# A change to a kernel

A Trainium2 kernel in raw Bass. Each change is traced through the code before it is run; then its result is given, and at the end why.

## The inputs

From the reference program:

~~~python
D_MODEL = 1024
BATCH = 1
SEQ = 1024
DEPTH = 1
NORM_EPS = 1e-6
RWKV_HEAD = 64
RWKV_HEADS = 8
RWKV_DIM = RWKV_HEADS * RWKV_HEAD
DECAY_LORA = 64
ICLR_LORA = 64
GATE_LORA = 160
GN_EPS = 64e-5
MLA_HEADS = 8
Q_LORA = 256
KV_LORA = 128
NOPE_DIM = 64
ROPE_DIM = 32
V_DIM = 64
ROPE_THETA = 10000.0
Q_BLOCK = 128
D_FF = 4 * D_MODEL
RWKV_SIZES = (RWKV_DIM, RWKV_DIM, RWKV_DIM, DECAY_LORA, ICLR_LORA, GATE_LORA)
RWKV_COLS = 3 * RWKV_DIM + DECAY_LORA + ICLR_LORA + GATE_LORA
IN_SIZES = (RWKV_COLS, Q_LORA, KV_LORA, ROPE_DIM, D_MODEL, D_MODEL)
IN_COLS = RWKV_COLS + Q_LORA + KV_LORA + ROPE_DIM + 2 * D_MODEL
kernel_name = 'hybrid_rwkv7_mla_gated_block'
_drawn_inputs = setup_inputs
def setup_inputs(seed: int = 0) -> dict:
    key = jax.random.key(seed)
    ks = jax.random.split(key, 32)
    f32 = jnp.float32
    L = DEPTH
    def nrm(k, shape, scale):
        return jax.random.normal(k, shape, f32) * scale
    def gain(k, shape):
        return 1.0 + 0.05 * jax.random.normal(k, shape, f32)
    return {
        'x': jax.random.normal(ks[0], (BATCH, SEQ, D_MODEL), f32),
        'positions': jnp.broadcast_to(jnp.arange(SEQ, dtype=jnp.int32)[None, :], (BATCH, SEQ)),
        'norm_mix': gain(ks[1], (L, D_MODEL)),
        'w_in': nrm(ks[2], (L, D_MODEL, IN_COLS), D_MODEL ** -0.5),
        'mu_shift': jax.random.uniform(ks[3], (L, RWKV_COLS), f32, 0.0, 1.0),
        'w0': jax.random.uniform(ks[4], (L, RWKV_DIM), f32, -6.0, 1.0),
        'w_up': nrm(ks[5], (L, DECAY_LORA, RWKV_DIM), 0.5 * DECAY_LORA ** -0.5),
        'a0': nrm(ks[6], (L, RWKV_DIM), 0.5),
        'a_up': nrm(ks[7], (L, ICLR_LORA, RWKV_DIM), 0.5 * ICLR_LORA ** -0.5),
        'g_up': nrm(ks[8], (L, GATE_LORA, RWKV_DIM), GATE_LORA ** -0.5),
        'k_k': 0.85 + 0.05 * jax.random.normal(ks[9], (L, RWKV_DIM), f32),
        'k_a': gain(ks[10], (L, RWKV_DIM)),
        'r_k': nrm(ks[11], (L, RWKV_HEADS, RWKV_HEAD), 0.1),
        'ln_w': gain(ks[12], (L, RWKV_DIM)),
        'ln_b': nrm(ks[13], (L, RWKV_DIM), 0.02),
        'w_o_rwkv': nrm(ks[14], (L, RWKV_DIM, D_MODEL), RWKV_DIM ** -0.5),
        'q_norm': gain(ks[15], (L, Q_LORA)),
        'w_uq': nrm(ks[16], (L, Q_LORA, MLA_HEADS * (NOPE_DIM + ROPE_DIM)), Q_LORA ** -0.5),
        'kv_norm': gain(ks[17], (L, KV_LORA)),
        'w_ukv': nrm(ks[18], (L, KV_LORA, MLA_HEADS * (NOPE_DIM + V_DIM)), KV_LORA ** -0.5),
        'w_o_mla': nrm(ks[19], (L, MLA_HEADS * V_DIM, D_MODEL), (MLA_HEADS * V_DIM) ** -0.5),
        'w_out': nrm(ks[20], (L, D_MODEL, D_MODEL), D_MODEL ** -0.5),
        'norm_ffn': gain(ks[21], (L, D_MODEL)),
        'w_ff_up': nrm(ks[22], (L, D_MODEL, D_FF), D_MODEL ** -0.5),
        'w_ff_down': nrm(ks[23], (L, D_FF, D_MODEL), D_FF ** -0.5),
        'norm_final': gain(ks[24], (D_MODEL,)),
    }
def setup_inputs(seed=0):
    import zlib
    import numpy as np
    out = dict(_drawn_inputs(seed))
    spreads = {}
    factors = {'w_up': 7.22,
     'k_k': 29.616,
     'k_a': 3.076,
     'ln_w': 17.054,
     'ln_b': 40.959,
     'q_norm': 8.0,
     'kv_norm': 8.0,
     'norm_ffn': 3.563,
     'r_k': 3.512}
    for name, (base, spread) in spreads.items():
        noise = np.random.default_rng([zlib.crc32(name.encode()), seed]).standard_normal(out[name].shape)
        drawn = base * np.exp(spread * noise) if base else spread * noise
        out[name] = jnp.asarray(drawn.astype(out[name].dtype))
    for name, factor in factors.items():
        out[name] = (out[name] * factor).astype(out[name].dtype)
    return out
~~~

## The kernel

This version passes the check below. Parts that the changes do not touch are left out, as marked.

~~~python
import numpy as np
import concourse.bass as bass
from concourse import mybir
from contextlib import ExitStack
F32, F32R, I32 = mybir.dt.float32, mybir.dt.float32r, mybir.dt.int32
ALU = mybir.AluOpType
ACT = mybir.ActivationFunctionType
AXX = mybir.AxisListType.X
P = 128
T, D, FF = 1024, 1024, 4096
NT, KD, NF = T // P, D // P, FF // P
HALF = 512
NH = 8
RH = 64
RD = NH * RH
RC = RD // P
# ... lines 17 to 23 left out
CH = 64
NC = T // CH
BL = 32
# ... lines 27 to 55 left out
    return 6 if c == RC - 1 else 7
TAIL = WINDOWS.index(("z", NRC - 1))
# ... lines 58 to 63 stand in the diff
TABLES = 4
OUTS = [o for g in range(2) for o in
# ... lines 66 to 94 left out
        self.sem, self.base, self.n = sem, 0, 0
# ... lines 96 to 100 left out
        self.outer, self.per = self.base + self.n, per
# ... lines 102 to 107 left out
        self.sem, self.start = sem, start
# ... lines 109 to 153 left out
def program(nc, a, out):
    ctx = ExitStack()
    top = {}
    def place(at_kb, *tensors):
        with ExitStack() as here:
            if at_kb:
                here.enter_context(nc.sbuf_tensor(f"gap{len(top)}", [P, int(at_kb * KB)], F32))
            got = [here.enter_context(nc.sbuf_tensor(n, s, t)) for n, s, t in tensors]
        used = at_kb + sum(int(np.prod(s[1:])) for _, s, _ in tensors) / KB
        top[tensors[0][0]] = used
        assert used <= 207, (tensors[0][0], used)
        return got
    def sem(name):
        return ctx.enter_context(nc.semaphore(name))
    with ctx:
# ... lines 169 to 213 left out
        zdif, zw, iclr, kk, rn, cum, einv, edec, ar, zb = place(
            107.25, ("zdif", [P, T], F32), ("zw", [P, T], F32), ("iclr", [P, T], F32), ("kk", [P, T], F32),
            ("rn", [P, T], F32), ("cum", [P, T], F32), ("einv", [P, T], F32), ("edec", [P, NC, CH + 1], F32),
            ("ar", [P, RC, 2, T], F32), ("zb", [P, RC, NT, 4, CH], F32))
# ... lines 218 to 220 left out
        lcs = rope_t[:].rearrange("p a h j -> p (a h j)")
        lst, = place(203.3125, ("lst", [P, NT * 2 * BL], F32))
# ... lines 223 to 233 stand in the diff
        vT, = place(91, ("vT", [P, NT, RC, P], F32))
        assert top["masked"] <= 91 and top["tt"] <= 139.3125 and top["zdif"] == 203.3125
        mq = (masked[:, 0], masked[:, 1])
        cm3 = cmask[:, 0, 0:3 * CH]
        yin = place(11, ("yin_hi", [P, RC, T], F32R), ("yin_lo", [P, RC, T], F32R))
        oin = place(171.3125, ("oin_hi", [P, RC, T], F32R), ("oin_lo", [P, RC, T], F32R))
        gT, oraw = place(144, ("gT", [P, RC, T], F32)) + place(123.25, ("oraw", [P, RC, T], F32))
        wo_raw, wo_hi, wo_lo = place(107, ("wo_raw", [P, 2, 2, RC, P], F32), ("wo_hi", [P, 2, 2, RC, P], F32R),
                                     ("wo_lo", [P, 2, 2, RC, P], F32R))
        mg = place(75, ("mg_hi", [P, KD, T], F32R)) + place(131, ("mg_lo", [P, KD, T], F32R))
        sgate0, mtmp = place(51, ("sgate0", [P, 2, T], F32)) + place(43, ("mtmp", [P, 2, HALF], F32))
        sgate1, = place(65, ("sgate1", [P, 2, T], F32))
        sg_in, sg_r = place(43, ("sg_in", [P, 2, T], F32)) + place(43, ("sg", [P, 2, T], F32R))
        sgt_in, sgt_r = place(139.3125, ("sgt_in", [P, T], F32)) + place(139.3125, ("sgt", [P, T], F32R))
        bonus_last, = place(163.3125, ("bonus_last", [P, RD], F32))
        sgate = (sgate0, sgate1)
        gup0, gup0_lo = place(203.3125, ("gup0", [P, RD], F32)) + place(203.3125, ("gup0_lo", [P, RD], F32R))
        gup0_hi, gup0_last = place(205.3125, ("gup0_hi", [P, RD - P], F32R)) + place(2.75, ("gup0_last", [P, P], F32R))
        gupt_in, gupt = place(5.25, ("gupt_in", [P, RD], F32)) + place(5.25, ("gupt", [P, RD], F32R))
# ... lines 253 to 279 left out
        for w, at in (("A11", 179), ("A22", 183), ("A12", 59), ("S3", 63), ("S2", 67), ("S1", 187), ("S4", 191)):
# ... lines 281 to 315 left out
        banks = ctx.enter_context(nc.psum_tensor("bank", [P, 8 * 512], F32))
        ps = [banks[:, 512 * i:512 * (i + 1)] for i in range(8)]
# ... lines 318 to 407 left out
        s_tn = sem("naturals_transposed")
        s_nat = sem("naturals_evacuated")
        s_pr = [sem(f"products_head{h}") for h in range(2)]
        s_m = sem("products_masked")
# ... lines 412 to 426 stand in the diff
        s_yc = sem("y_centered")
# ... lines 428 to 435 left out
        s_yt = sem("yT_evacuated")
# ... lines 437 to 492 left out
        def uq_parts(dst, src):
            heads = src.rearrange("p (h q) -> p h q", q=QH)
# ... lines 495 to 502 left out
            return 6 if i == NT - 1 else 7
# ... lines 504 to 510 stand in the diff
            return 4 + 2 * (i % 2) + w
# ... lines 512 to 517 left out
        def own(m):
            return slice(CH * m, CH * m + CH)
        def other(m):
            return slice(CH * (1 - m), CH * (1 - m) + CH)
        with nc.Block() as block:
            @block.sync
            def _(sp):
# ... lines 525 to 529 left out
                for name, rows, w in VROWS[4:]:
                    r0 = VAT[name]
                    src = a["r_k"][0].rearrange("(r q) k -> r (q k)", r=rows) if name == "r_k" else a[name][0].rearrange("(r w) -> r w", w=P)
                    sp.dma_start(vrow[r0:r0 + rows, 0:w], src).then_inc(s_vec, 16)
# ... lines 534 to 541 left out
                def store_chunk(w):
# ... lines 543 to 550 left out
                    elif n == NRC - 1:
                        sp.wait_ge(s_zl, 2)
                        for q in range(TAIL_STORES):
                            for m, src in enumerate((zhigh[q * TW:(q + 1) * TW, w % 2, 1:TQ + 1], zlow[q * TW:(q + 1) * TW, 0:TQ])):
                                sp.dma_start(gt_dram[m, :, q * TQ:(q + 1) * TQ], src.bitcast(F32)).then_inc(s_spg, 16)
                    elif 2 * RC <= n < 3 * RC:
                        sp.wait_ge(s_sh, shifted(w))
                        sp.dma_start(v_dram[n - 2 * RC], zdif[:]).then_inc(s_spv, 16)
# ... lines 559 to 651 left out
                sp.wait_ge(s_ibm, 2 * RC)
# ... lines 653 to 659 stand in the diff
                def load_wo(n, b):
# ... lines 661 to 666 left out
                sp.wait_ge(s_ibd, 2 * RC)
# ... lines 668 to 677 stand in the diff
                    sp.dma_start(sgt_in[r * TW:(r + 1) * TW, :], gt_dram[m]).then_inc(s_gup, 16)
# ... lines 679 to 685 stand in the diff
                sp.wait_ge(s_bv, NT)
# ... lines 687 to 819 left out
            def _(pool):
# ... lines 821 to 906 left out
                nc.gpsimd.memset(tt[:], 0.0).then_inc(s_z0z, 1)
# ... lines 908 to 911 left out
                nc.gpsimd.memset(state[:, 0], 0.0).then_inc(s_st, 1)
# ... lines 913 to 916 left out
                def bonus(i):
                    return bonus_last[:] if i == NT - 1 else bonus_six[:] if i == NT - 2 else bonus_odd[:] if i % 2 else rope_t[:].rearrange("p a h j -> p (a h j)")
                def spread_state(k):
                    pool.wait_ge(s_st, k + 1)
                    if k >= 4:
                        pool.wait_ge(s_ym, (k - 4) // 2 + 1)
                    for h in range(2):
                        r = slice(64 * h, 64 * h + 64)
                        ins = nc.gpsimd.tensor_scalar(statebd[r, k % 4, :, r], state[r, k % 2, :, :], 1.0, 0.0, ALU.mult, ALU.add)
                        if h == 0:
                            pch(pool, ins)
# ... lines 928 to 934 stand in the diff
                        ins = nc.gpsimd.tensor_tensor(heads[own(m)], values, sbon[own(m), i].unsqueeze(3).to_broadcast([CH, RC, 2, RH]),
# ... lines 936 to 940 left out
                    nc.gpsimd.tensor_tensor(bonus(i), bonus(i), lnb[:], ALU.add).then_inc(s_bv, 1)
                    pool.wait_ge(s_bv, i + 1)
                def finish_y(i):
                    y = yc[:, i % 3, :]
                    pool.wait_ge(s_yn, i + 1)
                    pch(pool, nc.gpsimd.tensor_tensor(y, y, lnw[:], ALU.mult))
                    nc.gpsimd.tensor_tensor(y, y, bonus(i), ALU.add).then_inc(s_pn, 1)
                    pool.wait_ge(s_pn, i + 1)
                for i in range(NT):
                    if 1 <= i < NT - 1:
# ... lines 951 to 957 stand in the diff
                        make_bonus(NT - 2)
# ... lines 959 to 975 left out
            def _(act):
# ... lines 977 to 996 left out
                for name, rows, w in VROWS[:4]:
# ... lines 998 to 1003 left out
                    src = a["mu_shift"][0, 0:rows * P] if name == "mu" else a[name][0]
                    act.dma_start(vrow[r0:r0 + rows, 0:w], src.rearrange("(r w) -> r w", w=P)).then_inc(s_vec, 16)
# ... lines 1006 to 1107 left out
                def evac_fill(n, g, bank, func):
                    act.wait_ge(s_cp, NT + 3 + 2 * n + g)
                    act.wait_ge(s_wcl, KD + 2 + n)
                    nc.scalar.activation(fz[:, g * HALF:(g + 1) * HALF], ps[bank][:], func).then_inc(s_ce, 1)
# ... lines 1112 to 1170 left out
                def squash(w):
# ... lines 1172 to 1175 left out
                    else:
                        act.wait_ge(s_sh, shifted(w))
                        cols = slice(0, TQ if w == TAIL else T)
                        nc.scalar.activation(zdif[:, cols], zdif[:, cols], ACT.Sigmoid).then_inc(s_zs, 1)
                        act.wait_ge(s_zs, n - (NRC - 2) + 2)
                        nc.scalar.activation(zhigh[:, w % 2, 1:1 + cols.stop], zdif[:, cols], ACT.Copy).then_inc(s_zh, 1)
# ... lines 1182 to 1211 left out
                def evac_l(c):
                    if c:
                        act.wait_ge(s_ls, 48 * c)
                    for h in range(2):
                        act.wait_ge(s_lm, 2 * c + h + 1)
                        src = ps[6 + h][:].rearrange("p (i s) -> p i s", s=CH)
# ... lines 1218 to 1254 left out
                        if w - r_window(c) == l_step(c):
                            evac_l(c)
# ... lines 1257 to 1291 stand in the diff
                        act.wait_ge(s_ysr, i)
                    nc.scalar.activation(ysq[:], yc[:, i % 3, :], ACT.Square).then_inc(s_ysq, 1)
                def root_y(i):
                    act.wait_ge(s_yv, i + 1)
                    nc.scalar.activation(small[:, 48:56], small[:, 40:48], ACT.Sqrt).then_inc(s_yr, 1)
                def evac_y(i):
                    act.wait_ge(s_ytm, i + 1)
                    nc.scalar.activation(vT[:, i, :, :], ps[yT_bank(i)][:].rearrange("p (c t) -> p c t", t=P), ACT.Copy).then_inc(s_yt, 1)
# ... lines 1300 to 1306 stand in the diff
                        act.wait_ge(s_gup, 64)
                        nc.scalar.activation(gupt_hi[TW:2 * TW, :], gupt_in[TW:2 * TW, :], ACT.Copy).then_inc(s_zh, 1)
                    elif n == 1:
# ... lines 1310 to 1314 left out
                def round_late_sigmoids():
                    act.wait_ge(s_gup, 112)
                    nc.scalar.activation(sgt_r[0:NS3, :], sgt_in[0:NS3, :], ACT.Copy).then_inc(s_zh, 1)
                    act.wait_ge(s_sgl, 16)
                    nc.scalar.activation(sg_r[:], sg_in[:], ACT.Copy).then_inc(s_zh, 1)
# ... lines 1320 to 1351 stand in the diff
                    if i == 1:
# ... lines 1353 to 1444 left out
                def rows_high(i):
                    if i < 4:
                        sl = slice(i * P, (i + 1) * P)
                        for w, raw in ((0, b11r), (1, b21r)):
                            act.wait_ge(*s_hT(2 * i + w + 1))
                            src = kt(ps[tr_bank(i, w)][:])
                            nc.scalar.activation(hT[0][:, 4 * w:4 * w + 4, sl], src, ACT.Copy).then_inc(s_hTh.sem, 1)
                            nc.scalar.activation(raw[:, :, sl], src, ACT.Copy).then_inc(s_raw.sem, 1)
# ... lines 1453 to 1467 left out
                def round_up(n):
                    w, g = UP_ORDER[n]
                    if w == "A22":
                        act.wait_ge(*s_ub[g % 2](16 * (g // 2 + 1)))
                        src = up_b[g % 2][:, 4:8, :]
                    elif w in wsum:
                        act.wait_ge(*s_ws(4 * g + ("S1", "S2", "S3", "S4").index(w) + 1))
                        src = wsum[w][:]
                    else:
                        act.wait_ge(*s_ua[g % 2](16 * (g // 2 + 1)))
                        src = up_a[g % 2][:, 0:4, :] if w == "A11" else up_a[g % 2][:, 4:8, :]
# ... lines 1479 to 1487 left out
                    nc.scalar.activation(split[up_place(w, g)][0][:], src, ACT.Copy).then_inc(s_uph.sem, 1)
# ... lines 1489 to 1493 left out
                def squared(n, dst, src):
                    nc.scalar.activation(dst, src, ACT.Relu).then_inc(s_fr, 1)
# ... lines 1496 to 1619 left out
            def _(dve):
# ... lines 1621 to 1766 left out
                for n, (kind, g, j) in enumerate(OUTS):
                    sl, bank = slice(g * HALF, (g + 1) * HALF), ps[out_bank(n)]
# ... lines 1769 to 1773 left out
                    if kind == "x":
                        if 2 * g + j:
                            dve.wait_ge(s_rs, 2 * g + j)
                        nc.vector.tensor_tensor(rp_cos[:], bank[:], cosT[:, sl], ALU.mult).then_inc(s_qd, 1)
                    elif kind == "rot":
                        nc.vector.tensor_tensor(rp_sin[:], bank[:], sinT[:, sl], ALU.mult).then_inc(s_qd, 1)
                    elif kind == "v":
                        nc.vector.tensor_copy(vm[:, j, :], bank[:]).then_inc(s_qd, 1)
                    else:
                        nc.vector.tensor_copy((qT if kind == "q" else kT)[0:NOPE, 2 * j + 1, sl], bank[NOPE:P, :]).then_inc(s_qd, 1)
# ... lines 1784 to 1923 left out
                def evac_l(c):
                    if c:
                        dve.wait_ge(s_ls, 48 * c)
                    for h in range(2):
                        dve.wait_ge(s_lm, 2 * c + h + 1)
                        src = ps[6 + h][:].rearrange("p (i s) -> p i s", s=CH)
# ... lines 1930 to 1943 left out
                def invert(r0, r1):
# ... lines 1945 to 1947 left out
                    for r in range(r0, r1):
                        cols, rows = r + 1, BL - 1 - r
# ... lines 1950 to 2007 left out
                def mask(i, hs):
                    dve.wait_ge(s_pr[0], 2 * i + hs + 1)
                    dve.wait_ge(s_pr[1], 2 * i + hs + 1)
                    if i >= 3:
                        dve.wait_ge(s_ym, i - 2)
                    both = banks[:, 512:1536].rearrange("p (h q) -> p h q", h=2)[:, :, 0:384]
# ... lines 2014 to 2026 stand in the diff
                    dch(dve, nc.vector.tensor_tensor(grown, grown, state[:, n % 2], ALU.add))
                    if n >= 2:
                        dve.wait_ge(s_sbd, n - 1)
                    nc.vector.tensor_tensor(state[:, (n + 1) % 2], grown, lam[:, :, n:n + 1].to_broadcast([P, RC, RH]),
                                            ALU.mult).then_inc(s_st, 1)
                def y_center(i):
                    dve.wait_ge(s_ym, i + 1)
                    y3 = ps[y_bank(i)][:].rearrange("p (h v) -> p h v", v=RH)
# ... lines 2035 to 2037 left out
                    nc.vector.scalar_tensor_tensor(yc[:, i % 3, :].rearrange("p (h v) -> p h v", v=RH),
                                                   small[:, 32:40].unsqueeze(2).to_broadcast([P, NH, RH]), -1.0 / RH, y3,
                                                   ALU.mult, ALU.add).then_inc(s_yc, 1)
                def y_var(i):
                    dve.wait_ge(s_ysq, i + 1)
                    nc.vector.tensor_reduce(small[:, 56:64], ysq[:].rearrange("p (h v) -> p h v", v=RH), AXX, ALU.add).then_inc(s_ysr, 1)
                    dve.wait_ge(s_ysr, i + 1)
                    nc.vector.tensor_scalar(small[:, 40:48], small[:, 56:64], 1.0 / RH, GN_EPS, ALU.mult, ALU.add).then_inc(s_yv, 1)
                def y_scale(i):
# ... lines 2047 to 2049 left out
                    nc.vector.tensor_tensor(y, y, small[:, 64:72].unsqueeze(2).to_broadcast([P, NH, RH]), ALU.mult).then_inc(s_yn, 1)
                def finish_y(i):
# ... lines 2052 to 2054 left out
                    dch(dve, nc.vector.tensor_tensor(yc[:, i % 3, :], yc[:, i % 3, :], lnw[:], ALU.mult))
                    nc.vector.tensor_tensor(yc[:, i % 3, :], yc[:, i % 3, :], bonus_last[:] if i == NT - 1 else bonus_six[:], ALU.add).then_inc(s_pn, 1)
# ... lines 2057 to 2067 left out
                                                ALU.subtract).then_inc(s_zl, 1)
                dve.wait_ge(s_msk, 1)
# ... lines 2070 to 2094 stand in the diff
                    if 1 <= i < NT - 1:
                        y_center(i - 1)
# ... lines 2097 to 2099 left out
                def y_gated(g, c):
                    dve.wait_ge(s_ge, RC * g + c + 1)
                    dve.wait_ge(s_yt, NT // 2 * (g + 1))
# ... lines 2103 to 2137 left out
                def merge(n, b, loads, m0, between=None, halves=(0, 1), po=None, woh=None):
                    for g in halves:
# ... lines 2140 to 2145 left out
                        banks = 4 * b + 2 * g
# ... lines 2147 to 2460 left out
            def _(pe):
                pe.wait_ge(s_const, 1)
                pe.wait_ge(s_posf, 1)
                nc.tensor.transpose(ps[6][:, 0:NT], posr[0:NT, :], ident[0:NT, 0:NT]).then_inc(s_vt, 1)
                pe.wait_ge(s_vec, 1 + 16 * (len(VROWS) - 1 + TAIL_STORES))
                nc.tensor.transpose(ps[7][:, 0:NV], vrow[0:NV, :], ident[0:NV, 0:NV]).then_inc(s_vt, 1)
# ... lines 2467 to 2476 left out
                def project_c(i, k0=0, k1=KD):
                    if i >= 2 and k0 == 0:
                        pe.wait_ge(s_ce, i - 1)
                    tok = slice(i * P, (i + 1) * P)
# ... lines 2481 to 2489 left out
                def tables():
                    pe.wait_ge(s_tb, 1)
                    for n in range(TABLES):
                        src = (cosn[:].rearrange("p i h j -> p i (h j)"), sinn[:].rearrange("p i h w j -> p i (h w j)"))[n // 2]
# ... lines 2494 to 2523 left out
                def project(n):
                    kind, g, j = OUTS[n]
                    bank = ps[out_bank(n)]
# ... lines 2527 to 2534 left out
                    if kind == "v":
                        tok = slice(j * P, (j + 1) * P)
# ... lines 2537 to 2616 left out
                def fill(bank, g, j0, j1):
                    for j in range(j0, j1):
                        k = j // 3
                        st, mv = ((fw_hi, uT[0]), (fw_lo, uT[0]), (fw_hi, uT[1]))[j % 3]
# ... lines 2621 to 2650 left out
                nc.tensor.transpose(ps[4][0:NT * NH, 0:P], psums[:, 0, :], ident[:]).then_inc(s_rtr, 1)
# ... lines 2652 to 2715 left out
                def l_products(c):
# ... lines 2717 to 2719 left out
                    for i in range(NT):
                        for h, m in ((0, 0), (1, 1), (0, 1), (1, 0)):
                            rows, tok = slice(64 * h, 64 * h + 64), slice(i * P + CH * m, i * P + CH * m + CH)
# ... lines 2723 to 2726 left out
                def inverse_first():
                    pe.wait_ge(s_zz, 16 * 8)
                    pe.wait_ge(*s_bn(1))
                    for n in range(0, NT * NH, 2):
                        for m in range(2):
                            rows = slice(CH * m, CH * m + CH)
# ... lines 2733 to 2737 left out
                def inverse_second():
                    for n in range(0, NT * NH, 2):
# ... lines 2740 to 2742 left out
                        for m in range(2):
                            rows = slice(CH * m, CH * m + CH)
# ... lines 2745 to 2769 left out
                tiles = ((0, 0), (1, 1), (0, 1), (1, 0))
# ... lines 2771 to 2784 stand in the diff
                                                      zb[:, c - 1 + w // 2, i, 2 * m:2 * m + 2, :].rearrange("p s t -> p (s t)"), ident[:])
                    ins.then_inc(s_tn, 1)
                def products(i, hs):
                    if i or hs:
                        pe.wait_ge(s_m, 2 * i + hs)
                    for q in range(2):
                        c = 2 * hs + q
                        for h, m in tiles:
                            rows, tok = slice(64 * h, 64 * h + 64), slice(i * P + CH * m, i * P + CH * m + CH)
                            slot = q * 192 + CH * (1 + m)
                            nc.tensor.matmul(ps[1 + h][other(m), slot:slot + CH], zb[rows, c, i, 1 + m, :], ar[rows, c, 1, tok],
                                             start=True, stop=True)
                        for h, m in tiles:
                            rows, tok = slice(64 * h, 64 * h + 64), slice(i * P + CH * m, i * P + CH * m + CH)
                            slots = ps[1 + h][own(m), q * 192:q * 192 + 3 * CH].rearrange("p (s t) -> p s t", t=CH)[:, 0:2 + m:1 + m, :]
                            ins = nc.tensor.matmul(slots, zb[rows, c, i, 3 * m, :], ar[rows, c, :, tok], start=True, stop=True)
# ... lines 2801 to 2857 stand in the diff
                                                   kb[:, i % 3, c, m, h * RH:(h + 1) * RH],
                                                   vu[:, (i + 1) % 3, m, c * P + h * RH:c * P + (h + 1) * RH], start=True, stop=True)
                    ins.then_inc(s_sm, 1)
                def y_product(i, c0, c1):
# ... lines 2862 to 2872 stand in the diff
                            nc.tensor.matmul(yb[r:r + CH, c * P:(c + 1) * P], ar[:, c, 1, i * P + r:i * P + r + CH],
                                             statebd[:, (2 * i + m) % 4, c, :], start=(c == c0), stop=False, skip_group_check=True)
                    for c in range(c0, c1):
                        for h in range(2):
                            o = slice(c * P + h * RH, c * P + (h + 1) * RH)
                            for m in range(2):
                                ins = nc.tensor.matmul(yb[own(m), o], mq[h][:, i % 3, c, 1 + m, :], vu[:, (i + 1) % 3, m, o],
                                                       start=False, stop=True, skip_group_check=True)
                    if c1 == RC:
                        ins.then_inc(s_ym, 1)
# ... lines 2883 to 2894 stand in the diff
                    ins.then_inc(s_ytm, 1)
                pe.wait_ge(s_v, 16 * RC)
                pe.wait_ge(s_ze, 2 * NW)
                naturals(0, 0)
# ... lines 2899 to 2935 stand in the diff
                pe.wait_ge(s_zl, 4)
                for n in range(2 * RC):
# ... lines 2938 to 2947 left out
                    nc.tensor.matmul(ps[g_bank(n)][:], gupt[0:NS3, c * P:(c + 1) * P], sgt_r[0:NS3, sl],
                                     start=False, stop=True).then_inc(s_gm, 1)
                def branch(b, g, w, slices=range(RC), first=False):
                    src, sl = (yin, oin)[w], slice(g * HALF, (g + 1) * HALF)
# ... lines 2952 to 2965 left out
                for b in range(2):
                    if b == 1:
                        pe.wait_ge(s_yc, NT)
# ... lines 2969 to 2977 left out
                pe.wait_ge(s_yt, NT - 1)
# ... lines 2979 to 2983 left out
                pe.wait_ge(s_yt, NT)
# ... lines 2985 to 3041 left out
                def pair(g, par, n, first, more, rows=None):
# ... lines 3043 to 3046 left out
                    if rows is not None:
                        pe.wait_ge(*s_hTl(rows))
# ... lines 3049 to 3147 left out
~~~

## The check

Each version is built for the chip and then run in the instruction-level simulator with its race detector on. The run must end, and the outputs must be finite and agree with the reference within bounds. A version can fail by a data race, a semaphore race, a deadlock, NaN or inf, wrong values, a read of memory that it has not written, or a refusal by the build. The simulator fills memory that was never written with NaN and refuses most reads of bytes that still belong to an earlier tile.

## Change 1, to the kernel above

~~~diff
--- before.py
+++ after.py
@@ -58,6 +58,7 @@
 TW, TQ = RWKV_COLS % P, T // 4
 TAIL_STORES = P // TW
 C_FIRST = 3
+NATS = 3
 def stored_late(w):
     return sum(2 * TAIL_STORES if m == NRC - 1 else 2 for kind, m in WINDOWS[:w] if kind == "z" and m > 3 * RC)
 G_STORES = stored_late(NW)
@@ -223,11 +224,10 @@
         lp, xs, xprod, zt = place(111.25, ("lp", [P, 2, BL, BL], F32), ("xs", [P, 2, BL, BL], F32), ("xprod", [P, 2, 256], F32),
                                   ("zt", [P, BL, BL], F32))
         tt, zl, xg = place(107.25, ("tt", [P, NT * NH, CH], F32), ("zl", [P, NT * NH, BL], F32), ("xg", [P, NT * NH, BL], F32))
-        (masked, ysq, lnw, lnb, kb, vu, yc, an, tat, statebd, state, wv, bonus_odd, bonus_six) = place(
+        (masked, ysq, lnw, lnb, kb, vu, yc, statebd, state, wv, bonus_odd, bonus_six) = place(
             11, ("masked", [P, 2, 3, RC, 3, CH], F32), ("ysq", [P, RD], F32),
             ("lnw", [P, RD], F32), ("lnb", [P, RD], F32), ("kb", [P, 3, RC, 2, P], F32),
             ("vu", [P, 3, 2, RD], F32), ("yc", [P, 3, RD], F32),
-            ("an", [P, 3, RC, P], F32), ("tat", [P, 2, 2, RC, CH], F32),
             ("statebd", [P, 4, RC, P], F32), ("state", [P, 2, RC, RH], F32),
             ("wv", [P, 2, 256], F32), ("bonus_odd", [P, RD], F32),
             ("bonus_six", [P, RD], F32))
@@ -412,15 +412,13 @@
         s_ibm = sem("inverse_block_products")
         s_iba = sem("inverse_blocks_evacuated_act")
         s_ibd = sem("inverse_blocks_evacuated_dve")
-        s_wm = sem("mv_product")
-        s_we = sem("mv_evacuated")
-        s_twm = sem("solved_mv_product")
-        s_tw = sem("solved_mv_evacuated")
-        s_tam = sem("solved_a_product")
-        s_tat = sem("solved_a_evacuated")
+        s_xm = sem("right_side_product")
+        s_xed = sem("right_side_evacuated_dve")
+        s_xea = sem("right_side_evacuated_act")
         s_sbd = sem("state_block_diagonal")
         s_um = sem("u_product")
-        s_us = sem("u_ready")
+        s_us = sem("u_even_heads_ready")
+        s_ua2 = sem("u_odd_heads_ready")
         s_sm = sem("state_product")
         s_st = sem("state_ready")
         s_ym = sem("y_product")
@@ -504,7 +502,7 @@
         def g_bank(n):
             return (1, 3, 4, 5)[n % 4]
         def yT_bank(i):
-            return 7 if i < NT - 4 else 2 * (i % 2)
+            return 0 if i < NT - 4 else 2 * (i % 2)
         def kt(x):
             return x.rearrange("p (k t) -> p k t", t=P)
         def tr_bank(i, w):
@@ -653,7 +651,7 @@
                 sp.wait_ge(s_gs[0], 16 * stored_gates(NW - 1 - (NW - 1) % 2))
                 sp.wait_ge(s_gs[1], 16 * stored_gates(NW - 1 - NW % 2))
                 load_v(NT // 2, NT)
-                sp.wait_ge(s_tam, 1)
+                sp.wait_ge(s_xm, 1)
                 sp.dma_start(lnw[:], a["ln_w"][0:1, :].partition_broadcast(P)).then_inc(s_ln, 16)
                 sp.dma_start(lnb[:], a["ln_b"][0:1, :].partition_broadcast(P)).then_inc(s_ln, 16)
                 wo_d = [a[n][0].rearrange("(k p) n -> p k n", p=P) for n in ("w_o_rwkv", "w_o_mla")]
@@ -668,10 +666,10 @@
                 sp.dma_start(gup0[:], a["g_up"][0][0:P, :]).then_inc(s_gup, 16)
                 for r in range(3):
                     sp.dma_start(gupt_in[r * TW:(r + 1) * TW, :], a["g_up"][0][P:LORA_G, :]).then_inc(s_gup, 16)
-                sp.wait_ge(s_tam, 2)
+                sp.wait_ge(s_xm, 3)
                 sp.wait_ge(s_zl, 3)
                 sp.dma_start(oraw[:], o_dram[:]).then_inc(s_or, 16)
-                sp.wait_ge(s_nat, RC * NT)
+                sp.wait_ge(s_nat, NATS * NT)
                 sp.wait_ge(s_m, 2 * NT)
                 sp.wait_ge(s_spg, 16 * G_STORES)
                 for r, m in enumerate((0, 0, 1)):
@@ -679,7 +677,7 @@
                 sp.wait_ge(s_ym, NT - 2)
                 sp.wait_ge(s_bv, NT - 2)
                 sp.dma_start(sg_in[:], g_dram[:]).then_inc(s_sgl, 16)
-                sp.wait_ge(s_twm, 2 * NT)
+                sp.wait_ge(s_um, 2 * NT)
                 for b in range(2):
                     load_wo(b, b)
                 sp.wait_ge(s_ym, NT)
@@ -928,7 +926,7 @@
                     ins.then_inc(s_sbd, 1)
                     pool.wait_ge(s_sbd, k)
                 def make_bonus(i):
-                    pool.wait_ge(s_nat, RC * i + 1)
+                    pool.wait_ge(s_nat, NATS * i + 1)
                     heads = bonus(i).rearrange("p (c h v) -> p c h v", h=2, v=RH)
                     for m in range(2):
                         values = vu[own(m), (i + 1) % 3, m, :].rearrange("p (c h v) -> p c h v", h=2, v=RH)
@@ -951,7 +949,7 @@
                         make_bonus(i - 1)
                     spread_state(2 * i + 1)
                     if i == NT - 1:
-                        pool.wait_ge(s_nat, RC * NT)
+                        pool.wait_ge(s_nat, NATS * NT)
                         pool.wait_ge(s_m, 2 * NT)
                         make_bonus(NT - 1)
                     if i == NT - 2:
@@ -1257,35 +1255,28 @@
                 for c in range(RC):
                     inverse_second(c)
                 def nat_evac(i, c):
-                    act.wait_ge(s_tn, RC * i + c + 1)
+                    act.wait_ge(s_tn, NATS * i + (c + 1) // 2 + 1)
                     if i >= 3:
                         act.wait_ge(s_ym, i - 2)
                         act.wait_ge(s_nv, i - 2)
                     if c == 0:
                         for m in range(2):
                             ins = nc.scalar.activation(vu[own(m), (i + 1) % 3, m, :], ps[0][own(m), :], ACT.Copy)
-                    elif c == 2:
-                        ins = nc.scalar.activation(an[:, i % 3], ps[0][:].rearrange("p (c v) -> p c v", v=P), ACT.Copy)
                     else:
                         ins = nc.scalar.activation(kb[:, i % 3, c - 1:c + 1], ps[0][:].rearrange("p (c m v) -> p c m v", m=2, v=P),
                                                    ACT.Copy)
                     ins.then_inc(s_nat, 1)
-                def w_evac(i, hs):
-                    n = 2 * i + hs
-                    act.wait_ge(s_wm, n + 1)
-                    nc.scalar.activation(wv[:, n % 2, :], ps[3][:, 0:256], ACT.Copy).then_inc(s_we, 1)
-                def tw_evac(i, hs):
-                    n = 2 * i + hs
-                    act.wait_ge(s_twm, n + 1)
+                def x_evac(n):
+                    r = own(n % 2)
+                    act.wait_ge(s_xm, n + 1)
+                    nc.scalar.activation(wv[r, 1, :], ps[4][r, 0:256], ACT.Copy).then_inc(s_xea, 1)
+                def u_copy(n):
+                    i, m = n // 2, n % 2
+                    act.wait_ge(s_um, n + 1)
                     if i >= 3:
                         act.wait_ge(s_ym, i - 2)
-                    for m in range(2):
-                        ins = nc.scalar.activation(vu[other(m), (i + 1) % 3, m, hs * 256:(hs + 1) * 256], ps[3][other(m), 256:512], ACT.Copy)
-                    ins.then_inc(s_tw, 1)
-                def tat_evac(i):
-                    act.wait_ge(s_tam, i + 1)
-                    for m, src in enumerate((ps[4][:, 0:256], ps[6][:, 256:512])):
-                        nc.scalar.activation(tat[:, i % 2, m], src.rearrange("p (c t) -> p c t", t=CH), ACT.Copy).then_inc(s_tat, 1)
+                    u = vu[other(m), (i + 1) % 3, m, :].rearrange("p (c h v) -> p c h v", h=2, v=RH)[:, :, 1, :]
+                    nc.scalar.activation(u, ps[6][other(m), 0:256].rearrange("p (c v) -> p c v", v=RH), ACT.Copy).then_inc(s_ua2, 1)
                 def square_y(i):
                     act.wait_ge(s_yc, i + 1)
                     if i:
@@ -1300,7 +1291,7 @@
                 def o_high(c):
                     act.wait_ge(s_or, 16)
                     if c == 0:
-                        act.wait_ge(s_tam, NT)
+                        act.wait_ge(s_m, 2 * NT)
                     nc.scalar.activation(oin[0][:, c, :], oraw[:, c, :], ACT.Copy).then_inc(s_wch, 1)
                 def round_gup(n):
                     if n == 0:
@@ -1320,32 +1311,32 @@
                 nat_evac(0, 0)
                 for i in range(-1, NT):
                     j = i + 1
-                    if 2 <= i < NT - 1:
+                    if i >= 0:
+                        x_evac(2 * i)
+                    if i >= 2:
                         square_y(i - 2)
+                    if i >= 0:
+                        u_copy(2 * i)
+                    if i == NT - 1:
+                        o_high(0)
                     if j < NT:
                         nat_evac(j, 1)
-                        w_evac(j, 0)
+                    if i >= 0:
+                        x_evac(2 * i + 1)
+                    if i >= 2:
+                        root_y(i - 2)
+                    if i >= 0:
+                        u_copy(2 * i + 1)
+                    if j < NT:
+                        nat_evac(j, 3)
+                    if i >= 3:
+                        evac_y(i - 3)
                     if i == NT - 1:
-                        o_high(0)
-                        square_y(i - 2)
                         o_high(1)
                         round_late_sigmoids()
                         o_high(2)
-                    if j < NT:
-                        nat_evac(j, 2)
-                    if i >= 3:
-                        evac_y(i - 3)
-                    if j < NT:
-                        tw_evac(j, 0)
-                    if i >= 2:
-                        root_y(i - 2)
-                    if j < NT:
-                        nat_evac(j, 3)
-                        w_evac(j, 1)
-                        tat_evac(j)
-                        tw_evac(j, 1)
-                        if j + 1 < NT:
-                            nat_evac(j + 1, 0)
+                    if j + 1 < NT:
+                        nat_evac(j + 1, 0)
                     if i == 0:
                         round_gup(0)
                         round_gup(1)
@@ -2014,13 +2005,17 @@
                     nc.vector.tensor_tensor(masked[:, :, i % 3, 2 * hs:2 * hs + 2].rearrange("p h c w t -> p h c (w t)"),
                                             both.rearrange("p h (c q) -> p h c q", c=2),
                                             cm3.unsqueeze(1).unsqueeze(1).to_broadcast([P, 2, 2, 3 * CH]), ALU.mult).then_inc(s_m, 1)
-                def u_add(n):
+                def x_evac(n):
+                    r = own(n % 2)
+                    dve.wait_ge(s_xm, n + 1)
+                    nc.vector.tensor_copy(wv[r, 0, :], ps[3][r, 0:256]).then_inc(s_xed, 1)
+                def u_copy(n):
                     i, m = n // 2, n % 2
                     dve.wait_ge(s_um, n + 1)
-                    dve.wait_ge(s_tw, 2 * (i + 1))
-                    u = vu[other(m), (i + 1) % 3, m, :].rearrange("p (c h v) -> p h c v", h=2, v=RH)
-                    both = banks[other(m), 5 * 512:7 * 512].rearrange("p (h q) -> p h q", h=2)[:, :, 0:256]
-                    nc.vector.tensor_tensor(u, both.rearrange("p h (c v) -> p h c v", v=RH), u, ALU.add).then_inc(s_us, 1)
+                    if i >= 3:
+                        dve.wait_ge(s_ym, i - 2)
+                    u = vu[other(m), (i + 1) % 3, m, :].rearrange("p (c h v) -> p c h v", h=2, v=RH)[:, :, 0, :]
+                    nc.vector.tensor_copy(u, ps[5][other(m), 0:256].rearrange("p (c v) -> p c v", v=RH)).then_inc(s_us, 1)
                 def state_update(n):
                     dve.wait_ge(s_sm, n + 1)
                     grown = ps[5][:, 256:512].rearrange("p (c v) -> p c v", v=RH)
@@ -2070,25 +2065,27 @@
                 for i in range(-1, NT):
                     j = i + 1
                     if i >= 0:
-                        u_add(2 * i)
+                        x_evac(2 * i)
+                        u_copy(2 * i)
                     if j < NT:
                         mask(j, 0)
                     if i >= 0:
                         state_update(2 * i)
+                    if i >= 2:
+                        y_var(i - 2)
+                    if i >= 0:
+                        x_evac(2 * i + 1)
                     if j < NT:
                         mask(j, 1)
+                    if i >= 0:
+                        u_copy(2 * i + 1)
                     if i == NT - 1:
                         o_low(0)
-                    if i >= 0:
-                        u_add(2 * i + 1)
-                    if i >= 2:
-                        y_var(i - 2)
-                    if j < NT and i >= 0:
-                        state_update(2 * i + 1)
-                    if i == NT - 1:
                         o_low(1)
                     if i >= 2:
                         y_scale(i - 2)
+                    if j < NT and i >= 0:
+                        state_update(2 * i + 1)
                     if i == 1:
                         gup_low(0)
                         gup_low(1)
@@ -2771,14 +2768,14 @@
                 def naturals(i, c):
                     tok = slice(i * P, (i + 1) * P)
                     if i or c:
-                        pe.wait_ge(s_nat, RC * i + c)
+                        pe.wait_ge(s_nat, NATS * i + (c + 1) // 2)
+                    if c == 0 and i >= 5:
+                        pe.wait_ge(s_yt, i - 4)
                     if i == NT // 2 and c == 0:
                         pe.wait_ge(s_v, 32 * RC)
                     for w in range(4):
                         if c == 0:
                             ins = nc.tensor.transpose(ps[0][:, w * P:(w + 1) * P], vT[:, i, w, :], ident[:])
-                        elif c == 2:
-                            ins = nc.tensor.transpose(ps[0][:, w * P:(w + 1) * P], ar[:, w, 0, tok], ident[:])
                         else:
                             m = w % 2
                             ins = nc.tensor.transpose(ps[0][:, w * P:(w + 1) * P],
@@ -2801,57 +2798,43 @@
                             if q == 1 and m == 1 - h:
                                 ins.then_inc(s_pr[h], 1)
                 def mv(i, hs):
-                    pe.wait_ge(s_nat, RC * i + 1)
+                    pe.wait_ge(s_nat, NATS * i + 1)
                     pe.wait_ge(s_m, 2 * i + hs + 1)
-                    if i or hs:
-                        pe.wait_ge(s_tw, 2 * i + hs)
+                    if i and hs == 0:
+                        pe.wait_ge(s_xed, 2 * i)
+                        pe.wait_ge(s_xea, 2 * i)
                     for q in range(2):
+                        c = 2 * hs + q
                         for h in range(2):
                             for m in range(2):
-                                rows = slice(CH * m, CH * m + CH)
-                                ins = nc.tensor.matmul(ps[3][rows, (2 * q + h) * RH:(2 * q + h + 1) * RH],
-                                                       mq[h][rows, i % 3, 2 * hs + q, 0, :],
-                                                       vu[rows, (i + 1) % 3, m, (2 * (2 * hs + q) + h) * RH:(2 * (2 * hs + q) + h + 1) * RH],
-                                                       start=True, stop=True)
-                    ins.then_inc(s_wm, 1)
-                def solve_mv(i, hs):
-                    pe.wait_ge(s_we, 2 * i + hs + 1)
-                    for q in range(2):
-                        for h in range(2):
-                            for m in range(2):
-                                rows, v0 = slice(CH * m, CH * m + CH), (2 * q + h) * RH
-                                ins = nc.tensor.matmul(ps[3][other(m), 256 + v0:256 + v0 + RH], tt[rows, 16 * (2 * hs + q) + 2 * i + h, :],
-                                                       wv[rows, (2 * i + hs) % 2, v0:v0 + RH], start=True, stop=True)
-                    ins.then_inc(s_twm, 1)
-                def solve_a(i):
-                    pe.wait_ge(s_nat, RC * i + 3)
-                    if i:
-                        pe.wait_ge(s_tat, 2 * i)
-                        pe.wait_ge(s_us, 2 * i)
-                    for c in range(RC):
-                        for m, h in tiles:
-                            rows = slice(CH * m, CH * m + CH)
-                            bank, o = ((4, 0), (6, 256))[m]
-                            ins = nc.tensor.matmul(ps[bank][64 * h:64 * h + 64, o + c * CH:o + (c + 1) * CH],
-                                                   an[rows, i % 3, c, h * RH:(h + 1) * RH], tt[rows, 16 * c + 2 * i + h, :],
-                                                   start=True, stop=True)
-                    ins.then_inc(s_tam, 1)
-                def u_product(n):
+                                rows = own(m)
+                                nc.tensor.matmul(ps[3 + h][rows, c * RH:(c + 1) * RH], mq[h][rows, i % 3, c, 0, :],
+                                                 vu[rows, (i + 1) % 3, m, (2 * c + h) * RH:(2 * c + h + 1) * RH],
+                                                 start=(c == 0), stop=False, skip_group_check=True)
+                def right_side(n):
                     i, m = n // 2, n % 2
-                    pe.wait_ge(s_tat, 2 * (i + 1))
                     pe.wait_ge(s_st, n + 1)
-                    if n:
-                        pe.wait_ge(s_us, n)
+                    tok = slice(i * P + CH * m, i * P + CH * m + CH)
                     for c in range(RC):
                         for h in range(2):
                             rows = slice(64 * h, 64 * h + 64)
-                            ins = nc.tensor.matmul(ps[5 + h][other(m), c * RH:(c + 1) * RH], tat[rows, i % 2, m, c, :],
-                                                   state[rows, n % 2, c, :], start=True, stop=True)
+                            ins = nc.tensor.matmul(ps[3 + h][own(m), c * RH:(c + 1) * RH], ar[rows, c, 0, tok],
+                                                   state[rows, n % 2, c, :], start=False, stop=True, skip_group_check=True)
+                    ins.then_inc(s_xm, 1)
+                def u_product(n):
+                    i, m = n // 2, n % 2
+                    pe.wait_ge(s_xed, n + 1)
+                    pe.wait_ge(s_xea, n + 1)
+                    for c in range(RC):
+                        for h in range(2):
+                            ins = nc.tensor.matmul(ps[5 + h][other(m), c * RH:(c + 1) * RH], tt[own(m), 16 * c + 2 * i + h, :],
+                                                   wv[own(m), h, c * RH:(c + 1) * RH], start=True, stop=True)
                     ins.then_inc(s_um, 1)
                 def state_product(n):
                     i, m = n // 2, n % 2
-                    pe.wait_ge(s_nat, RC * (i + 1))
+                    pe.wait_ge(s_nat, NATS * (i + 1))
                     pe.wait_ge(s_us, n + 1)
+                    pe.wait_ge(s_ua2, n + 1)
                     for c in range(RC):
                         for h in range(2):
                             ins = nc.tensor.matmul(ps[5][64 * h:64 * h + 64, 256 + c * RH:256 + (c + 1) * RH],
@@ -2862,11 +2845,10 @@
                     yb = ps[y_bank(i)]
                     if c0 == 0:
                         pe.wait_ge(s_us, 2 * i + 2)
+                        pe.wait_ge(s_ua2, 2 * i + 2)
                         pe.wait_ge(s_sbd, 2 * i + 1)
                         if 1 <= i < NT - 1:
                             pe.wait_ge(s_yc, i)
-                        if 2 <= i < NT - 1:
-                            pe.wait_ge(s_yt, min(i - 1, NT - 4))
                     for c in range(c0, c1):
                         for m in range(2):
                             r = CH * m
@@ -2883,12 +2865,10 @@
                 def transpose_y(i):
                     pe.wait_ge(s_pn, i + 1)
                     if i < NT - 4:
-                        pe.wait_ge(s_yc, i + 2)
-                        if i:
-                            pe.wait_ge(s_yt, i)
+                        pe.wait_ge(s_nat, NATS * (i + 5))
                     else:
                         pe.wait_ge(s_yt, i - 1)
-                        pe.wait_ge(s_nat, RC * NT)
+                        pe.wait_ge(s_nat, NATS * NT)
                         pe.wait_ge(s_m, 2 * NT)
                     for c in range(RC):
                         ins = nc.tensor.transpose(ps[yT_bank(i)][:, c * P:(c + 1) * P], yc[:, i % 3, c * P:(c + 1) * P], ident[:])
@@ -2899,37 +2879,41 @@
                 for i in range(-1, NT - 1):
                     j = i + 1
                     if i >= 0:
+                        right_side(2 * i)
+                    products(j, 0)
+                    if i >= 0:
                         u_product(2 * i)
-                    products(j, 0)
                     naturals(j, 1)
                     if i >= 0:
                         state_product(2 * i)
                     products(j, 1)
-                    mv(j, 0)
+                    if i >= 0:
+                        right_side(2 * i + 1)
+                    if i >= 1:
+                        y_product(i - 1, 0, 2)
                     if i >= 0:
                         u_product(2 * i + 1)
-                    naturals(j, 2)
+                    naturals(j, 3)
+                    if i >= 0:
+                        state_product(2 * i + 1)
+                    if i >= 1:
+                        y_product(i - 1, 2, RC)
                     if i >= 3:
                         transpose_y(i - 3)
                     if j == 0:
                         pe.wait_ge(s_iba, RC + RC)
                         pe.wait_ge(s_ibd, RC + RC)
-                    solve_mv(j, 0)
-                    if i >= 0:
-                        state_product(2 * i + 1)
-                    naturals(j, 3)
-                    if i >= 1:
-                        y_product(i - 1, 0, RC)
+                    mv(j, 0)
                     mv(j, 1)
-                    solve_a(j)
-                    solve_mv(j, 1)
                     if j + 1 < NT:
                         naturals(j + 1, 0)
+                right_side(2 * NT - 2)
+                y_product(NT - 2, 0, 2)
                 u_product(2 * NT - 2)
-                y_product(NT - 2, 0, 2)
+                y_product(NT - 2, 2, RC)
                 state_product(2 * NT - 2)
-                y_product(NT - 2, 2, RC)
                 transpose_y(NT - 4)
+                right_side(2 * NT - 1)
                 u_product(2 * NT - 1)
                 y_product(NT - 1, 0, RC)
                 pe.wait_ge(s_zh, 7)
~~~

### Trace

1. Hunks in order.
   - `NATS = 3` is added.
   - `an` (6 KB) and `tat` (4 KB) leave the placement at 11, so `statebd` through `bonus_six` move down by 10 KB.
   - Six semaphores are replaced by `s_xm`, `s_xed`, `s_xea` and `s_ua2`.
   - `yT_bank` for i < 4 goes from 7 to 0.
   - SP waits change: `s_tam` becomes `s_xm`, `RC * NT` becomes `NATS * NT`, `s_twm` becomes `s_um`.
   - Pool counts `s_nat` by `NATS`.
   - ACT gets `x_evac` (bank 4 to `wv[r, 1]`) and `u_copy` (bank 6 to odd heads of `vu`). `nat_evac` loses c = 2. `o_high(0)` now waits for `s_m`. The loop is reordered.
   - DVE gets `x_evac` (bank 3 to `wv[r, 0]`) and `u_copy` (bank 5 to even heads), in a new order.
   - PE: `mv` opens groups in banks 3 and 4. The new `right_side` adds `ar[..., 0, ...]` times `state`. `u_product` reads `tt` and `wv`. `solve_mv` and `solve_a` go. `y_product` is split, and the waits of `transpose_y` and `naturals` change.

2. Space. The list is now masked 18, ysq 2, lnw 2, lnb 2, kb 12, vu 12, yc 6, statebd 8, state 2, wv 2 and two bonuses 4, which is 70 KB. It ends at 81, under the asserted 91. `statebd` is at 65 to 73 and `state` at 73 to 75. `sgate1` at 65 now lies over `statebd`; its load is left out, as are the waits before the early memset of `state`. No verdict rests on these.

3. Counts of `s_tn` and `s_nat`. `NATS * i + (c + 1) // 2 + 1` gives 1, 2, 3 for c = 0, 1, 3. For tile 7 that is 22, 23, 24. `naturals(7, 3)` waits for 23, met by `nat_evac(7, 1)`. `state_product(2 * i)` waits for `3 * (i + 1)`, met by the previous trip. All agree.

4. Do the accumulation groups survive? `mv(j, 0)` uses `start=(c == 0)` once per bank 3 + h and per half of 64 partitions, before any other column there. Per the Trainium skill's PSUM page, that clears the bits of the bank in the written quadrants, so c = 1..3 overwrite and `right_side` then adds where bits are set. `mv(j, 1)` never starts a group. `mv` for tile j waits for `s_xed` and `s_xea` at 2j, which covers both halves of tile j - 1. Tile 0 comes after the `s_iba`/`s_ibd` waits. Sound. In `y_product(i, 2, RC)` the second start clears only bits of finished columns.

5. Engines on shared banks. `right_side(2i+1)` writes bank 3 and 4 partitions 64..127, while `x_evac(2i)` reads 0..63. It also waits for `s_st` at 2i+2, which follows those reads through `u_product(2i)` and `state_product(2i)`. Closed. `u_product(n)` writes banks 5 and 6 after x_evac(n). The earlier u in them was consumed: `state_product(n-1)` waited for `s_us` and `s_ua2` at n.

6. Bank 0 for transposed y. In trip i = 3, `transpose_y(0)` waits for `s_nat` at 15, which is naturals of tile 4 evacuated; `naturals(5, 0)` then waits for `s_yt` at 1. In trip 6, `transpose_y(3)` uses bank 0 with `s_nat` at 24. Next, `transpose_y(4)` also uses bank 0 and asks `s_yt` only for 3. Can it overwrite tile 3 before `evac_y(3)`? PE first runs `u_product(14)`, which waits for `s_xea` at 15. That increment is ACT's `x_evac(14)` in trip 7, queued behind `evac_y(3)` of trip 6, and the Trainium skill's TensorE page calls ACT strict FIFO. Closed.

7. Cycles, trip i = 2.
   - PE: right_side(4), products(3,0), u_product(4), naturals(3,1), state_product(4), products(3,1), right_side(5), y_product(1,0,2), u_product(5), naturals(3,3), state_product(5).
   - DVE: x_evac(4), u_copy(4), mask(3,0), state_update(4), y_var(0), x_evac(5), mask(3,1), u_copy(5), y_scale(0), state_update(5).
   - ACT: x_evac(4), square_y(0), u_copy(4), nat_evac(3,1), x_evac(5), root_y(0), u_copy(5), nat_evac(3,3).

   `y_product(1)` needs `s_yc` at 1, from trip 1. `state_update(5)` needs `s_sbd` at 4, whose spread needs `s_ym` at 1, also from trip 1. No cycle appears in the printed lines.

8. New read of `ar[rows, c, 0, tok]`. It runs until n = 15, at tokens 960..1023. The old reader, `naturals(i, 2)`, finished with tile 7's naturals. What else lies over `ar`? From 107.25: seven 4 KB tensors reach 135.25, and `edec` is 16 * 65 * 4 = 4160 bytes, ending at 139.3125. So `ar` begins at 139.3125, and `ar[:, 0, 0, :]` is 139.3125 to 143.3125. `sgt_in`, [P, T] at 139.3125, covers exactly that plane, same column for same token.

9. When is `sgt_in` written? SP waits for `s_xm` at 3, `s_zl` at 3, `s_nat` at `NATS * NT` = 24, `s_m` at 16 and `s_spg`. It then issues three DMAs into rows `r * TW` on, with TW = 1824 % 128 = 32, so partitions 0..95, all 1024 columns. `s_nat` at 24 comes from `nat_evac(7, 3)`, after `naturals(7, 3)`, in PE trip i = 6. The last right side before that is `right_side(13)`. `right_side(14)` and `right_side(15)` come after the loop and read `ar[0:64, 0, 0, 896:1024]` and `ar[64:128, 0, 0, 896:1024]`.

10. Does any wait close it? `s_xm` is asked only to 3, not 16. The `s_um` wait at 2 * NT comes after these DMAs in SP's list. `s_m` at 16 comes from mask(7, 1), which needs products(7, 1), not the last two right sides. `right_side(14)` waits only for `s_st` at 15; that state follows `right_side(13)` and nothing of the DMA. Neither side is ordered against the other. The `s_spg` wait concerns stores of gate data and cannot depend on the last right sides. The bytes would become g sigmoid values under a live operand.

11. Remaining overlaps. `bonus_last` at 163.3125 to 165.3125 lies over `ar[:, 3, 0, 0:512]`, tokens of tiles 0..3 only, and is written after `s_nat` at 24: safe. `oin` at 171.3125 is over `zb`, and `o_high(0)` waits for `s_m` at 16 behind `nat_evac(7, 3)`: safe. `wo_raw` at 107 is over `tt`, behind `s_um` at 16: safe. ACT's rounding of `sgt_r` follows `u_copy(15)`: safe.

12. Groups, counts and bank 0 hold. The DMA into `sgt_in` against the last two right sides is unordered on every schedule, since the life of plane 0 of `ar` grew while the waits stayed at the end of the naturals. Wrong values could follow, but the detector meets the unordered accesses first. The forecast is a data race in SBUF.

Verdict before the run: it fails with a data race (chance of passing: 4 in 100).

### Result

The version failed with a data race.

~~~text
PsumBankConflict: PSUM bank conflict (core 0): PE WRITE(bank) and the earlier PE WRITE(bank) both use PSUM bank 4, partitions 0-31, and nothing orders them: the earlier instruction is PE instruction #3176 and engine PE is only synchronized with PE instructions through #3161. PSUM collision: two Tensor Engine matmuls from different row tiles (stationary operands at SBUF partitions 0 and 64, tiling mode 64x64) write the same PSUM bank quadrant (partitions 0-63 and 0-63) without ordering. The PE array runs different row tiles of one tiling mode concurrently; on trn2 this is NRT error 1004 (PSUM_COLLISION) at 4 or more fp32 columns per matmul and silently wrong sums at 1-2 columns.
Prior Instruction I-11484 :  PE Matmult out=[dt.float32@bank_set+2240:[[4096, 64], [1, 64]]] in=[dt.float32@vu_set+1472:[[3072, 64], [1, 64]], dt.float32@masked_set+2880:[[4608, 64], [1, 64]]] start_tensor_calc=False stop_tensor_calc=False tile_size=(64, 64) tile_position=(0, 0) 
Current Instruction I-11493 :  PE Matmult out=[dt.float32@bank_set+2048:[[4096, 64], [1, 64]]] in=[dt.float32@state_set+32768:[[512, 64], [1, 64]], dt.float32@ar_set+524288:[[8192, 64], [1, 64]]] start_tensor_calc=False stop_tensor_calc=True tile_size=(64, 64) tile_position=(64, 0) 
~~~

## Trying a fix

The message names two PE writes into bank 4, partitions 0-31. I-11484 is `mv` at h = 1, m = 0, c = 3: column 2240 is 2048 + 192, its operands start at partition 0. I-11493 is `right_side(0)` at h = 1, c = 0, its operands starting at partition 64. `mv` contracts over `own(m)`, `right_side` over head h, so wherever h differs from m two row tiles meet in one quadrant; queue order does not order them. The new `right_side` accumulating into banks 3 and 4 set it off. A repair must make PE wait for the completion of both `mv` calls of the tile. A semaphore on `mv` serves every tile; `s_nat` has no later transpose for tile 7. Step 10's separate race at `sgt_in` also stands; SP must wait for all sixteen right sides.

~~~diff
--- before.py
+++ after.py
@@ -413,4 +413,5 @@
         s_iba = sem("inverse_blocks_evacuated_act")
         s_ibd = sem("inverse_blocks_evacuated_dve")
+        s_wm = sem("mv_product")
         s_xm = sem("right_side_product")
         s_xed = sem("right_side_evacuated_dve")
@@ -671,4 +672,5 @@
                 sp.dma_start(oraw[:], o_dram[:]).then_inc(s_or, 16)
                 sp.wait_ge(s_nat, NATS * NT)
+                sp.wait_ge(s_xm, 2 * NT)
                 sp.wait_ge(s_m, 2 * NT)
                 sp.wait_ge(s_spg, 16 * G_STORES)
@@ -2809,9 +2811,11 @@
                             for m in range(2):
                                 rows = own(m)
-                                nc.tensor.matmul(ps[3 + h][rows, c * RH:(c + 1) * RH], mq[h][rows, i % 3, c, 0, :],
+                                ins = nc.tensor.matmul(ps[3 + h][rows, c * RH:(c + 1) * RH], mq[h][rows, i % 3, c, 0, :],
                                                  vu[rows, (i + 1) % 3, m, (2 * c + h) * RH:(2 * c + h + 1) * RH],
                                                  start=(c == 0), stop=False, skip_group_check=True)
+                    ins.then_inc(s_wm, 1)
                 def right_side(n):
                     i, m = n // 2, n % 2
+                    pe.wait_ge(s_wm, 2 * (i + 1))
                     pe.wait_ge(s_st, n + 1)
                     tok = slice(i * P + CH * m, i * P + CH * m + CH)
~~~

Each tile has two `mv` calls, so 2 * (i + 1) covers exactly those issued before its right sides, and the next `mv` already waits for both evacuations. The SP wait for 16 orders the `sgt_in` loads after `right_side(15)`, which needs none of them; ACT asks for the loads only after `u_copy(15)`. The risk lies in overlays with left-out writers, such as `sgate1` over `statebd`, which the early stop hid. Passing is more likely than not. Chance of passing: 74 in 100.

The patched version passed the check.

The patch cures the conflict: `right_side` now waits for both `mv` calls of its tile. The pass does not prove that the `sgt_in` wait was needed, since no run tested it alone. Both uses of "must" in the try hold only for this layout: PE must wait while `mv` and `right_side` share banks 3 and 4, and SP must wait while `sgt_in` lies over `ar`. Whether `sgt_in` could move rests on left-out placements. The patched version was not run on a chip.

## Why change 1 failed

The Trainium skill's PSUM page gives the rule: two TensorE writes from different row tiles of one tiling mode into one bank quadrant collide if they run at once, and software must order them. Before the change `mv` raised `s_wm`, and `solve_mv`, which wrote its bank from the other row tile, waited for the evacuation behind it.

A chip is exposed too: error 1004 at four or more fp32 columns, and these have 64. No chip run is shown.

The trace in hindsight. The outcome was reached by a wrong cause: steps 8 to 10 blamed the DMA into `sgt_in`, while the message names two matmuls. Step 4 is false in "Sound.": it judged the accumulation flags and passed over this pair. Step 5 tested the banks against evacuations, not this pair. Step 12 is false in "Groups, counts and bank 0 hold" as a clearance of the groups, and in "the detector meets the unordered accesses first": it stopped at tile 0's matmuls. Its forecast of "a data race in SBUF" also named the wrong memory, since the reported conflict is in PSUM. The `sgt_in` overlap of steps 8 to 10 follows from the printed lines, but the failing run stopped before it, and the patched version orders it with a wait, so neither run confirms or refutes it. Step 2 left two overlaps open on left-out lines; the patched version passed with both in place.

To carry over. When a matmul writes a bank quadrant that another matmul also writes, whether or not it accumulates, compare the start partitions of the two matmuls' operands as well as the accumulation flags. If the row tiles differ and the tiling mode is the same, look for an explicit drain, or a wait on the first matmul's completion, or on something that follows that completion, such as the evacuation of its result.
